# A change to a kernel

A Trainium2 kernel in raw Bass. Each change is traced through the code before it is run; then its result is given, and at the end why.

## The inputs

From the reference program:

~~~python
D_MODEL = 1024
BATCH = 1
SEQ = 256
DEPTH = 1
DEC_BATCH = 8
DEC_SEQ = 8
PAST_LEN = 2048
PAGE_SIZE = 128
LRU_WIDTH = D_MODEL
LRU_HEADS = 16
LRU_BLOCK = LRU_WIDTH // LRU_HEADS
LRU_C = 8.0
CONV_A_WIDTH = 4
SC_WIDTH = D_MODEL
CONV_B_WIDTH = 3
IN_WIDTH = 2 * LRU_WIDTH + 3 * SC_WIDTH + 2 * D_MODEL
N_EXPERTS = 32
TOP_K = 4
D_FF = D_MODEL
SWIGLU_LIMIT = 7.0
SWIGLU_ALPHA = 1.702
MOE_BLOCK = 128
LN_EPS = 1e-5
DEEPNORM_ALPHA = (2.0 * DEPTH) ** 0.25
DEEPNORM_BETA = (8.0 * DEPTH) ** -0.25
kernel_name = "hawk_shortconv_moe_deepnorm_step"
_drawn_inputs = setup_inputs
def setup_inputs(seed: int = 0) -> dict:
    key = jax.random.key(seed)
    ks = jax.random.split(key, 26)
    nrm = lambda k, shape, scale: scale * jax.random.normal(k, shape, jnp.float32)
    u = jax.random.uniform(ks[9], (DEPTH, LRU_WIDTH), jnp.float32, 0.9, 0.999)
    a0 = u ** (1.0 / LRU_C)
    lru_lambda = jnp.log(a0) - jnp.log1p(-a0)
    return {
        "x_prompt": nrm(ks[0], (BATCH, SEQ, D_MODEL), 1.0),
        "x_sample": nrm(ks[1], (DEC_BATCH, DEC_SEQ, D_MODEL), 1.0),
        "state_rglru_h": nrm(ks[2], (DEPTH, DEC_BATCH, LRU_WIDTH), 0.5),
        "state_rglru_conv": nrm(ks[3], (DEPTH, DEC_BATCH, CONV_A_WIDTH - 1, LRU_WIDTH), 1.0),
        "state_shortconv": nrm(ks[4], (DEPTH, DEC_BATCH, CONV_B_WIDTH - 1, SC_WIDTH), 1.0),
        "w_in": nrm(ks[5], (DEPTH, D_MODEL, IN_WIDTH), D_MODEL ** -0.5),
        "b_in": nrm(ks[6], (DEPTH, IN_WIDTH), 0.02),
        "conv_a_w": nrm(ks[7], (DEPTH, CONV_A_WIDTH, LRU_WIDTH), CONV_A_WIDTH ** -0.5),
        "conv_a_b": nrm(ks[8], (DEPTH, LRU_WIDTH), 0.02),
        "lru_wa": nrm(ks[10], (DEPTH, LRU_HEADS, LRU_BLOCK, LRU_BLOCK), LRU_BLOCK ** -0.5),
        "lru_ba": nrm(ks[11], (DEPTH, LRU_WIDTH), 0.02),
        "lru_wx": nrm(ks[12], (DEPTH, LRU_HEADS, LRU_BLOCK, LRU_BLOCK), LRU_BLOCK ** -0.5),
        "lru_bx": nrm(ks[13], (DEPTH, LRU_WIDTH), 0.02),
        "lru_lambda": lru_lambda,
        "conv_b_w": nrm(ks[14], (DEPTH, CONV_B_WIDTH, SC_WIDTH), CONV_B_WIDTH ** -0.5),
        "w_out": nrm(ks[15], (DEPTH, D_MODEL, D_MODEL), DEEPNORM_BETA * D_MODEL ** -0.5),
        "ln1_g": 1.0 + nrm(ks[16], (DEPTH, D_MODEL), 0.02),
        "ln1_b": nrm(ks[17], (DEPTH, D_MODEL), 0.02),
        "router_w": nrm(ks[18], (DEPTH, D_MODEL, N_EXPERTS), D_MODEL ** -0.5),
        "router_b": nrm(ks[19], (DEPTH, N_EXPERTS), 0.01),
        "w_gu": nrm(ks[20], (DEPTH, N_EXPERTS, D_MODEL, 2 * D_FF), D_MODEL ** -0.5),
        "b_gu": nrm(ks[21], (DEPTH, N_EXPERTS, 2 * D_FF), 0.02),
        "w_down": nrm(ks[22], (DEPTH, N_EXPERTS, D_FF, D_MODEL), DEEPNORM_BETA * D_FF ** -0.5),
        "b_down": nrm(ks[23], (DEPTH, N_EXPERTS, D_MODEL), 0.02),
        "ln2_g": 1.0 + nrm(ks[24], (DEPTH, D_MODEL), 0.02),
        "ln2_b": nrm(ks[25], (DEPTH, D_MODEL), 0.02),
    }
def setup_inputs(seed=0):
    import zlib
    import numpy as np
    out = dict(_drawn_inputs(seed))
    spreads = {}
    factors = {'lru_ba': 8.0,
     'lru_bx': 7.129,
     'router_b': 3.084,
     'b_gu': 8.0,
     'b_down': 6.379,
     'ln2_g': 2.85,
     'ln2_b': 2.807}
    for name, (base, spread) in spreads.items():
        noise = np.random.default_rng([zlib.crc32(name.encode()), seed]).standard_normal(out[name].shape)
        drawn = base * np.exp(spread * noise) if base else spread * noise
        out[name] = __import__('jax').numpy.asarray(drawn.astype(out[name].dtype))
    for name, factor in factors.items():
        out[name] = (out[name] * factor).astype(out[name].dtype)
    return out
~~~

## The kernel

This version passes the check below. Parts that the changes do not touch are left out, as marked.

~~~python
from contextlib import ExitStack
import concourse.bass as bass
from concourse import mybir
P = 128
D = 1024
KC = D // P
SEQ, DB, DS = 256, 8, 8
NS = DB * DS
T = SEQ + NS
TILES = [(0, P), (P, P), (2 * P, NS)]
IN_W = 7 * D
NP = 7 * KC
RING = 4
PB = 4
SLOTS, UNITS = 10, 6
WIDE = 4 * D
LOOP = 14
ALONE = (0, LOOP, LOOP + 2)
AHEAD = 3
NE, TOPK, FF = 32, 4, 1024
ROWS = 64
MAX_EXTRA = T * TOPK // ROWS
NB = (T + ROWS - 1) // ROWS
HALF = 512
ALPHA = 2.0 ** 0.25
EPS = 1e-5
LIMIT, SW_ALPHA = 7.0, 1.702
XA, GA, BG, CG, V, MA, MB = range(7)
ORDER = [XA, CG, V, GA, BG, MA, MB]
CAW, CAB, LBA, LBX, LAM, CBW, BIN = 0, 32, 40, 48, 56, 64, 88
NPRM = BIN + 7 * KC
ALU = mybir.AluOpType
ACT = mybir.ActivationFunctionType
AX_X = mybir.AxisListType.X
# ... lines 35 to 37 left out
U32 = mybir.dt.uint32
ds = bass.ds
XB, TB, CB = 2, 3, (4, 6, 4)
LAST_SUMS = ((1, 6), (0, 4), (2, 0))
T_ORDER = (2, 0, 1)
XT_BANK = {2: 5, 0: 0, 1: 2}
PREV, LIST = LOOP - 1, 24
class Chain:
    def __init__(self, eng, sem):
        self.eng, self.sem, self.n, self.off = eng, sem, 0, 0
    def __call__(self, ins):
        ins.then_inc(self.sem, 1)
        self.n += 1
        self.eng.wait_ge(self.sem, self.off + self.n)
def hybrid_layer(nc, x_prompt, x_sample, state_h, state_conv, state_sc, w_in, b_in, conv_a_w,
# ... lines 53 to 57 left out
    with ctx:
        def sb(name, shape, dt=F32):
            return ctx.enter_context(nc.sbuf_tensor(name, shape, dt))
        def sem(name):
            return ctx.enter_context(nc.semaphore(name))
        base = -(-nc.sbuf_base // 32) * 32
        size = (nc.sbuf_usable_end - base) // 32 * 32
        ctx.enter_context(nc.sbuf_tensor("arena", [P, size // 4], F32))
        slot = 4 * WIDE
        XT, X1 = SLOTS * slot, SLOTS * slot + 12 * D
        MID = X1 + 12 * D
        MID_SIZE = 10 * D
        at = [MID + MID_SIZE]
        def place(name, shape, offset, dt=F32):
            return nc.alloc_sbuf_tensor_at(name, shape, dt, offset=base + offset)
        def small_tile(name, shape, dt=F32):
            n = 4
            for d in shape[1:]:
                n *= d
            at[0] += -(-n // 32) * 32
            assert at[0] <= size, at[0] - size
            return place(name, shape, at[0] - -(-n // 32) * 32, dt)
# ... lines 80 to 86 left out
        def in_dsm(n):
            dat[0] += n
            assert dat[0] <= 2 * D
            return dsm[:, dat[0] - n:dat[0]]
# ... lines 91 to 109 left out
        xT = place("xT", [P, KC, T], MID)
# ... lines 111 to 116 left out
        upper = place("upper", [P, P], at[0] - 8 * T)
        ones = place("ones", [P, P], at[0] - 8 * T + 4 * P)
        rb = place("rb", [P, NE], at[0] - 8 * T + 8 * P)
        iota = small_tile("iota", [P, ROWS])[:, :]
        rw = small_tile("rw", [P, KC, NE])
        esel4 = place("esel4", [P, 2, 2, ROWS], at[0] - 4 * KC * NE, F32R)
        posm = small_tile("posm", [P, 3, NE])
        gate = small_tile("gate", [P, 3, NE])
        where4 = small_tile("where4", [P, 2, NE])
        row_at = small_tile("row_at", [P, NB + 1])
        shift = small_tile("shift", [P, NB + 1])[:, :]
        items = small_tile("items", [1, 2, LIST], I32)
# ... lines 129 to 131 left out
        small = small_tile("small", [P, 8])
        row_no = small_tile("row_no", [P, 1])
        PS = ctx.enter_context(nc.psum_tensor("PS", [P, 8, HALF], F32))
# ... lines 135 to 141 left out
        def halves(ap):
            return ap.rearrange("p (a n) -> p a n", a=2)
        def pr(t):
            return t[:, 0:SEQ]
        def sm(t):
            return t[:, SEQ:T].rearrange("p (b s) -> p b s", b=DB)
        mid = place("mid", [P, MID_SIZE // 4], MID)
        xg_sb, xgT_f = (mid[:, i * HALF:(i + 1) * HALF] for i in range(2))
        ys = place("ys", [P, 2, HALF], MID + 8 * HALF, F32R)
        def y_rows(a, low):
            first = ROWS * (a ^ low)
            return ys[first:first + ROWS, a, :]
# ... lines 154 to 161 left out
        pos4 = mid[:, 5 * HALF - 3 * P:5 * HALF].rearrange("p (t a h e) -> p t a h e", t=3, a=2, h=2)
        rat = [0]
        def route(n):
            rat[0] += n
            assert rat[0] <= D
            return x_tok[:, 2, rat[0] - n:rat[0]]
        lg = route(96).rearrange("p (t e) -> p t e", t=3)
        mask = route(96).rearrange("p (t e) -> p t e", t=3)
        cnt, ext, incl, excl = (route(32) for _ in range(4))
        top = route(24).rearrange("p (t k) -> p t k", t=3)
        idx = route(24).bitcast(U32).rearrange("p (t k) -> p t k", t=3)
        idf = route(24).rearrange("p (t k) -> p t k", t=3)
        ek = route(12).rearrange("p (t k) -> p t k", t=3)
        es = route(3)
        tab = route(64).rearrange("p (a e) -> p a e", a=2)
        hit, low = route(32), route(32)
        tabc = route(2)
        prf = route(12)
        oh4 = mid[:, 5 * HALF - 384:5 * HALF].rearrange("p (t k e) -> p t k e", t=3, k=TOPK)
        og4 = mid[:, 2 * HALF:2 * HALF + 384].rearrange("p (t k e) -> p t k e", t=3, k=TOPK)
        x_in = sem("x_in")
        prm_in, st_in, wab_in, misc_in, ln_in = (sem(n) for n in
                                                 ("prm_in", "st_in", "wab_in", "misc_in", "ln_in"))
# ... lines 185 to 190 left out
        const_ok, zero_ok, pool_own = sem("const_ok"), sem("zero_ok"), sem("pool_own")
# ... lines 192 to 202 left out
        x1_turned, x1T_ok, lg_done, lg_taken = (sem(n) for n in ("x1_turned", "x1T_ok", "lg_done", "lg_taken"))
        top_ok, exp_ok = sem("top_ok"), sem("exp_ok")
        mask_ok, rank_done, gate_ok = sem("mask_ok"), sem("rank_done"), sem("gate_ok")
        pos_ok, pos_turned, posT_ok = sem("pos_ok"), sem("pos_turned"), sem("posT_ok")
        g4_ok, gate_turned, gT_ok = sem("g4_ok"), sem("gate_turned"), sem("gT_ok")
        tab_ok, tab_done, items_ok = sem("tab_ok"), sem("tab_done"), sem("items_ok")
        oh_ok = sem("oh_ok")
        xg_done, xg_ok, tx_done, xgT_ok = (sem(n) for n in ("xg_done", "xg_ok", "tx_done", "xgT_ok"))
# ... lines 211 to 223 left out
        def landed(n, it):
            twice = 2 if (n - UNITS * LOOP) % SLOTS < 2 else 1
            return it * (16 * twice) + 16 * (n // SLOTS + 1 + (n % SLOTS < 4))
        def rows_in(i):
            return i + 1 if i < LOOP + 2 else i + 2
        @block.sync
        def _(sp):
            def load_piece(q):
                if q >= RING:
                    sp.wait_ge(lo_ok, q - RING + 1)
                col = ORDER[q % 7] * D + (q // 7) * P
                sp.dma_start(raw[:, q % RING], win_v[:, :, col:col + P]).then_inc(raw_in[q % RING], 16)
            def rows_of_unit(n, e):
                u, e = n % UNITS, ds(n // UNITS, 1) if e is None else ds(e, 1)
                if u < 4:
                    return 2, w_gu[0, e, 2 * u * P:2 * (u + 1) * P, :].rearrange("a (p j) n -> p (a j) n", j=2)
                u -= 4
                return 4, w_down[0, e, 4 * u * P:4 * (u + 1) * P, :].rearrange("a (p j) n -> p (a j) n", j=4)
            def load_unit(n, e=None):
                k, src = rows_of_unit(n, e)
                sp.dma_start(ring[:, n % SLOTS, :].rearrange("p (j n) -> p j n", j=k), src)\
                  .then_inc(unit_in[n % SLOTS], 16)
            def load_half(n, j):
                sp.dma_start(ring[:, n, j * 2 * D:(j + 1) * 2 * D], rows_of_unit(n, None)[1][:, j, :])\
                  .then_inc(unit_in[n], 16)
# ... lines 249 to 321 left out
            sp.wait_ge(used, n_more * (2 * UNITS) + (UNITS * NE - SLOTS + 1))
            sp.dma_start(ln2g, ln2_g[0:1, :].to_broadcast([P, D])).then_inc(ln2_in, 16)
            sp.dma_start(ln2b, ln2_b[0:1, :].to_broadcast([P, D])).then_inc(ln2_in, 16)
            for q, (t, _) in enumerate(LAST_SUMS):
                t0, n = TILES[t]
# ... lines 327 to 334 left out
        def _(pool):
            pool.memset(ident[:, :], 0.0).then_inc(pool_own, 1)
            pool.memset(upper[:, :], 1.0).then_inc(pool_own, 1)
            pool.memset(ones[:, :], 1.0).then_inc(const_ok, 1)
            pool.wait_ge(pool_own, 2)
            pool.affine_select(out=ident[:, :], in_=ident[:, :], compare_op=ALU.not_equal, fill=1.0,
                               base=0, pattern=[[-1, P]], channel_multiplier=1).then_inc(const_ok, 1)
            pool.affine_select(out=upper[:, :], in_=upper[:, :], compare_op=ALU.is_gt, fill=0.0,
                               base=0, pattern=[[1, P]], channel_multiplier=-1).then_inc(const_ok, 1)
            pool.memset(wab, 0.0).then_inc(zero_ok, 1)
            pool.iota(iota, pattern=[[1, ROWS]], base=0, channel_multiplier=0,
                      allow_small_or_imprecise_dtypes=True).then_inc(const_ok, 1)
            pool.iota(row_no[:, :], pattern=[[0, 1]], base=0, channel_multiplier=1,
                      allow_small_or_imprecise_dtypes=True).then_inc(const_ok, 1)
            for q, (t, _) in enumerate(LAST_SUMS[:2]):
                n = TILES[t][1]
                pool.wait_ge(scaled_ok, q + 1)
                pool.tensor_tensor(x1[0:n, t, :], x1[0:n, t, :], ln2g[0:n, :], ALU.mult).then_inc(pool_own, 1)
                pool.wait_ge(pool_own, q + 3)
                pool.tensor_tensor(x1[0:n, t, :], x1[0:n, t, :], ln2b[0:n, :], ALU.add).then_inc(out_ok, 1)
        @block.scalar
        def _(act):
            def split_high(q):
                act.wait_ge(raw_in[q % RING], 16 * (q // RING + 1))
                if q >= RING:
                    act.wait_ge(proj_done, q - RING + 1)
                act.activation(w_hi[:, q % RING], raw[:, q % RING], ACT.Copy).then_inc(hi_ok, 1)
# ... lines 362 to 410 left out
            def turned(q):
                t0, n = TILES[T_ORDER[q]]
                act.wait_ge(x1_turned, q + 1)
                b = XT_BANK[T_ORDER[q]]
                if n == P:
                    src = PS[:, b:b + 2, :].rearrange("p a (k m) -> p (a k) m", m=P)
                else:
                    src = PS[:, b, :].rearrange("p (k m) -> p k m", m=n)
                act.activation(xT[:, :, t0:t0 + n], src, ACT.Copy).then_inc(x1T_ok, 1)
            act.wait_ge(wout_done, 1)
            act.activation(x1[0:NS, 2, HALF:D], PS[64:64 + NS, 4, :], ACT.Copy).then_inc(shifted, 1)
            for q, t in enumerate(T_ORDER):
                n = TILES[t][1]
# ... lines 424 to 436 left out
                           (sc_sample[0].rearrange("b j d -> (b j) d"), 16)):
                act.dma_start(dst, so_rows[row:row + n, :]).then_inc(so_out, 16)
                row += n
            act.wait_ge(top_ok, 1)
            act.activation(ek, ek, ACT.Exp).then_inc(exp_ok, 1)
            def take_xg(count):
                act.wait_ge(xg_done, count)
                act.activation(xg_sb, PS[:, XB, :], ACT.Copy).then_inc(xg_ok, 1)
            def take_xgT(count):
                act.wait_ge(tx_done, count)
                act.activation(xgT_f, PS[:, TB, :], ACT.Copy).then_inc(xgT_ok, 1)
            take_xg(1)
            take_xgT(1)
# ... lines 450 to 453 left out
            def one_expert(i, it):
                act.wait_ge(gm_ok, 2 * it + (i + 1))
                act.activation(th, gm, ACT.Tanh, scale=SW_ALPHA / 2).then_inc(th_ok, 1)
                if i + 1 < NE:
                    take_xg(2 * it + (rows_in(i) + 1))
                act.wait_ge(ht_done, 2 * it + (i + 1))
                act.activation(hT_f, PS[:, TB, :], ACT.Copy, scale=0.5).then_inc(hT_ok, 1)
                if i + 1 < NE:
                    take_xgT(2 * it + (rows_in(i) + 1))
                act.wait_ge(used, 2 * UNITS * it + UNITS * (i + 1))
                for a in range(2):
                    act.activation(y_rows(a, 0), PS[64 * a:64 * a + 64, XB, :], ACT.Copy).then_inc(yhi_ok, 1)
# ... lines 466 to 488 left out
        def _(pe):
            mm = pe.matmul
            def keep_busy(n, bank):
                for _ in range(n):
                    mm(PS[:, bank, 0:P], ones[:, :], ones[:, :], start=True, stop=True)
# ... lines 494 to 512 left out
            with pe.Fori(0, KC // PB) as g:
                for q in range(7 * PB):
# ... lines 515 to 524 left out
                    if j == 6:
# ... lines 526 to 528 left out
                        for a in range(2):
                            mm(PS[:, 6 + a, 0:T], wcur[:, a, :], xc, start=True, stop=True).then_inc(gates_done, 1)
            pe.wait_ge(proj_taken, KC + 7 * KC)
            def project(t, a, ks):
                t0, n = TILES[t]
                out = PS[64 * a:64 * a + n, 4, :] if t == 2 else PS[0:n, 2 * t + a, :]
                for k in ks:
                    last = mm(out, mixT[:, k, t0:t0 + n], slot_out[:, k // 2, k % 2, a * HALF:(a + 1) * HALF],
                              start=(k == 0), stop=(k == KC - 1))
                return last
# ... lines 539 to 551 left out
            def turn_x1(q):
                n = TILES[T_ORDER[q]][1]
                pe.wait_ge(x1_ok, q + 1)
                for k in range(KC):
                    b = XT_BANK[T_ORDER[q]] + (k * n) // HALF
                    o = (k * n) % HALF
                    last = pe.transpose(PS[:, b, o:o + n], x1[0:n, T_ORDER[q], k * P:(k + 1) * P], ident[0:n, 0:n])
                last.then_inc(x1_turned, 1)
            def logits(q):
                t = T_ORDER[q]
                t0, n = TILES[t]
                pe.wait_ge(x1T_ok, q + 1)
                for k in range(KC):
                    last = mm(PS[0:n, 4, t * NE:(t + 1) * NE], xT[:, k, t0:t0 + n], rw[:, k, :],
                              start=(k == 0), stop=(k == KC - 1))
                return last
            pe.wait_ge(misc_in, 32)
            turn_x1(0)
            turn_x1(1)
            pe.wait_ge(gates_taken, 2 + 2 * KC)
            for k in range(KC):
                last = pe.transpose(PS[0:54, 6 + k // 4, (k % 4) * P:(k % 4 + 1) * P], so[:, k, :], ident[:, :])
            last.then_inc(so_turned, 1)
            logits(0)
            logits(1)
            keep_busy(3, 1)
            turn_x1(2)
            keep_busy(2, 1)
            logits(2).then_inc(lg_done, 1)
            keep_busy(12, 1)
            pe.wait_ge(mask_ok, 1)
            for t in range(4):
                terms = [(ones, u) for u in range(min(t, 3))] + ([(upper, t)] if t < 3 else [])
                for q, (m, u) in enumerate(terms):
                    last = mm(PS[:, 5, t * NE:(t + 1) * NE], m[:, :], mask[:, u, :],
                              start=(q == 0), stop=(q == len(terms) - 1))
            last.then_inc(rank_done, 1)
            pe.wait_ge(so_ok, 1)
            def gather(count):
                pe.wait_ge(oh_ok, count)
                for t, (t0, n) in enumerate(TILES):
                    for a in range(2):
                        last = mm(PS[64 * a:64 * a + 64, XB, :], onehot[0:n, t, :],
                                  x1[0:n, t, a * HALF:(a + 1) * HALF], start=(t == 0), stop=(t == 2))
                last.then_inc(xg_done, 1)
            def turn_x(src, done):
                for v in range(2):
                    for j in range(2):
                        last = pe.transpose(PS[:, TB, (2 * v + j) * P:(2 * v + j + 1) * P],
                                            src[:, 2 * P * v + j:2 * P * (v + 1):2], ident[:, :])
                last.then_inc(done, 1)
            def turn_h(src, done):
                for j in range(4):
                    last = pe.transpose(PS[:, TB, j * P:(j + 1) * P], src[:, j:HALF:4], ident[:, :])
                last.then_inc(done, 1)
            def combine(t, par, bank):
                t0, n = TILES[t]
                for a in range(2):
                    last = mm(PS[0:n, bank + a, :], onehotT[:, par, t0:t0 + n], ys[:, a, :], start=True, stop=True)
                last.then_inc(c_done, 1)
            keep_busy(6, 1)
            gather(1)
            pe.wait_ge(g4_ok, 1)
            for t, (t0, n) in enumerate(TILES):
# ... lines 616 to 628 left out
            def unit(n, it):
                pe.wait_ge(unit_in[n % SLOTS], landed(n, it))
                return ring[:, n % SLOTS, :]
            def chosen(par):
                return esel4[:, par].rearrange("p a r -> p (a r)")
            def add_bias(par):
                for b in range(2):
                    mm(PS[:, b, :], chosen(par), bias4[:, b, :], start=True, stop=False)
            def gated_bias(t, bank):
                t0, n = TILES[t]
                for a in range(2):
                    rows = slice(64 * a, 64 * a + 64)
                    mm(PS[0:n, bank + a, :], gT_hi[rows, t0:t0 + n], bias4[rows, 2, :], start=True, stop=False)
                    last = mm(PS[0:n, bank + a, :], gT_lo[rows, t0:t0 + n], bias4[rows, 2, :], start=False, stop=True)
                last.then_inc(c_done, 1)
            def one_expert(i, it):
                s, n = i % 2, UNITS * i
                def sum_up(t):
                    if i == 0:
                        gated_bias(t, CB[t])
                    else:
                        combine(t, 1 - s, CB[t])
                pe.wait_ge(xgT_ok, 2 * it + rows_in(i))
                if i in ALONE:
                    add_bias(s)
                for u in range(4):
                    w = unit(n + u, it)
                    for j in range(2):
                        for b in range(2):
# ... lines 658 to 662 left out
                if i == 0:
                    pe.wait_ge(posT_ok, 1)
                mm(PS[:, TB, 0:T], chosen(s), posT4[:, :], start=True, stop=True).then_inc(spread_done, 1)
                if i > 0:
                    pe.wait_ge(ylo_ok, 2 * it + i)
# ... lines 668 to 679 left out
                if i + 1 < NE:
                    if i + 1 not in ALONE:
                        add_bias(1 - s)
                    pe.wait_ge(xg_ok, 2 * it + (rows_in(i) + 1))
                    pe.wait_ge(hT_ok, 2 * it + (i + 1))
                    turn_x(xg_sb, tx_done)
# ... lines 686 to 705 left out
            gather(2 * n_more + rows_in(LOOP + 2))
            pe.wait_ge(xg_ok, 2 * n_more + rows_in(LOOP + 2))
            turn_x(xg_sb, tx_done)
            for i in range(LOOP + 2, NE):
# ... lines 710 to 715 left out
        def _(dve):
# ... lines 717 to 719 left out
            def split_low(q):
                dve.wait_ge(hi_ok, q + 1)
                dve.tensor_tensor(w_lo[:, q % RING], raw[:, q % RING], w_hi[:, q % RING].bitcast(F32),
                                  ALU.subtract).then_inc(lo_ok, 1)
            split_low(0)
            for k in range(KC):
                dve.wait_ge(proj_taken, k + 1)
                dve.tensor_tensor(x_lo[:, k, :], PS[:, k % 6, 0:T], x_hi[:, k, :].bitcast(F32), ALU.subtract)\
# ... lines 728 to 734 left out
            link(dve.tensor_scalar(q, lam, -1.0, None, ALU.mult))
            dve.tensor_tensor(ab, lam, q, ALU.max).then_inc(prm_ok, 1)
            link(dve.tensor_scalar(sp2, q, 0.0, None, ALU.max))
            split_low(2)
# ... lines 739 to 747 left out
            link(dve.scalar_tensor_tensor(out=q, in0=q, scalar=2.0, in1=sp2, op0=ALU.mult, op1=ALU.add))
            dve.tensor_scalar(sp2, q, 2.0, None, ALU.mult).then_inc(prm_ok, 1)
            dve.wait_ge(gates_taken, 2)
            dve.memset(small[:, :], 0.0).then_inc(block_ok, 1)
            def par(col, c):
                return prm[:, ds(c + col, 1)]
            def stt(out, in0, scalar, in1, op0, op1):
                return dve.scalar_tensor_tensor(out=out, in0=in0, scalar=scalar, in1=in1, op0=op0, op1=op1)
            dve.wait_ge(wab_in, 64)
            split_low(3)
            for c in range(KC):
                def ahead(j):
                    if 7 * c + j < NP:
                        split_low(7 * c + j)
                def taken(j):
                    dve.wait_ge(proj_taken, c * 7 + (KC + j))
                def state(lo, n):
                    return stT[:, ds(c, 1), lo:lo + n].rearrange("p a r -> p (a r)")
                def rows_of(lo, n):
                    return so[:, ds(c, 1), lo:lo + n].rearrange("p a r -> p (a r)")
                def by_seq(ap, j):
                    return ap.rearrange("p (b j) -> p b j", j=j)
# ... lines 770 to 828 left out
            def statistics(t, n, src, h):
                link(dve.bn_stats(stat[0:n, t, h, :], src[:, h, :]))
            def normalise(t, n, src, count, g, b):
                link(dve.bn_aggr(mv[0:n, t, 0:2], stat[0:n, t, :, :]))
                dve.tensor_scalar(mv[0:n, t, 2:3], mv[0:n, t, 1:2], (4 if count < 3 else 1) * EPS, None, ALU.add)\
                   .then_inc(var_ok, 1)
                dve.wait_ge(var_ok, count + 1)
                if b is not None:
                    stt(halves(x1[0:n, t, :]), src, mv[0:n, t, 0:1], halves(g[0:n, :]), ALU.subtract, ALU.mult)
                dve.wait_ge(std_ok, count + 1)
                v, r, w = (mv[0:n, t, k:k + 1] for k in (2, 4, 5))
                link(dve.reciprocal(r, mv[0:n, t, 3:4]))
                link(stt(w, r, v, r, ALU.mult, ALU.mult))
                link(dve.tensor_scalar(w, w, -0.5, 1.5, ALU.mult, ALU.add))
                link(dve.tensor_tensor(r, r, w, ALU.mult))
                if b is None:
                    return stt(mv[0:n, t, 6:7], mv[0:n, t, 0:1], -1.0, r, ALU.mult, ALU.mult)
                return stt(x1[0:n, t, :], x1[0:n, t, :], r, b[0:n, :], ALU.mult, ALU.add)
            dve.wait_ge(ln_in, 32)
            for q, t in enumerate(T_ORDER):
                n = TILES[t][1]
                for h in range(2):
                    dve.wait_ge(wout_done, 1 if t == 2 else 2 * t + 2 + h)
                    cols = slice(h * HALF, (h + 1) * HALF)
                    if t == 2 and h == 1:
# ... lines 854 to 858 left out
                    statistics(t, n, halves(x1[0:n, t, :]), h)
                normalise(t, n, halves(x1[0:n, t, :]), q, ln_g, ln_b).then_inc(x1_ok, 1)
            dve.wait_ge(wout_done, 5)
            dve.memset(lg[:, 2, :], 0.0)
            dve.memset(items[0:1, :, :], 0.0).then_inc(zero_ok, 1)
            id4 = ident[:, :].rearrange("p (a h e) -> p a h e", a=2, h=2)
            dve.tensor_tensor(where4[:, :, :], id4[:, :, 0, :], id4[:, :, 1, :], ALU.add)
            link(dve.tensor_scalar(shift, iota[:, 0:NB + 1], float(ROWS), None, ALU.mult))
            for a in range(2):
                rows = slice(a * ROWS, (a + 1) * ROWS)
                dve.tensor_scalar(row_at[rows, :], shift[rows, :], row_no[rows, 0:1], float(-a * ROWS),
                                  ALU.add, ALU.add)
            dve.wait_ge(zero_ok, 2)
            dve.tensor_copy(items[0:1, 0, 0:3], iota[0:1, PREV:PREV + 3])
            dve.wait_ge(lg_done, 1)
            dve.wait_ge(misc_in, 32)
            dve.wait_ge(x1_ok, 3)
            dve.tensor_tensor(lg[:, 0:2, :], PS[:, 4, 0:2 * NE].rearrange("p (t e) -> p t e", t=2),
                              rb[:, :].unsqueeze(1).to_broadcast([P, 2, NE]), ALU.add)
            link(dve.tensor_copy(small[:, 0:1], ones[:, 0:1]))
            link(dve.tensor_tensor(lg[0:NS, 2, :], PS[0:NS, 4, 2 * NE:3 * NE], rb[0:NS, :], ALU.add))
            for t in range(3):
                last = dve.max(top[:, t, :], lg[:, t, :])
            link(last)
            for t in range(3):
                last = dve.max_index(idx[:, t, :], top[:, t, :], lg[:, t, :])
            link(last)
            dve.tensor_copy(idf, idx)
            dve.tensor_tensor(ek, top[:, :, 0:TOPK], top[:, :, 0:1].to_broadcast([P, 3, TOPK]), ALU.subtract)\
               .then_inc(top_ok, 1)
            dve.wait_ge(top_ok, 1)
            for t in range(3):
                last = dve.tensor_tensor(oh4[:, t], iota[:, 0:NE].unsqueeze(1).to_broadcast([P, TOPK, NE]),
                                         idf[:, t, 0:TOPK].unsqueeze(2).to_broadcast([P, TOPK, NE]), ALU.is_equal)
            link(last)
            link(dve.tensor_reduce(mask, oh4.rearrange("p t k e -> p t e k"), AX_X, ALU.add))
            dve.memset(mask[NS:P, 2, :], 0.0).then_inc(mask_ok, 1)
            dve.wait_ge(exp_ok, 1)
            link(dve.tensor_reduce(es, ek, AX_X, ALU.add))
            link(dve.reciprocal(es, es))
            link(dve.tensor_tensor(ek, ek, es.unsqueeze(2).to_broadcast([P, 3, TOPK]), ALU.mult))
            for t in range(3):
                last = dve.tensor_tensor(og4[:, t], oh4[:, t],
                                         ek[:, t, :].unsqueeze(2).to_broadcast([P, TOPK, NE]), ALU.mult)
            link(last)
            link(dve.tensor_reduce(gate[:, :, :], og4.rearrange("p t k e -> p t e k"), AX_X, ALU.add))
            dve.memset(gate[NS:P, 2, :], 0.0).then_inc(gate_ok, 1)
            dve.wait_ge(gate_ok, 1)
            dve.memset(pos4, 0.0)
            dve.wait_ge(rank_done, 1)
            dve.tensor_copy(cnt, PS[:, 5, 3 * NE:4 * NE])
            link(stt(posm[:, :, :], PS[:, 5, 0:3 * NE].rearrange("p (t e) -> p t e", t=3), 1.0, mask, ALU.add, ALU.mult))
            link(dve.tensor_scalar(posm[:, :, :], posm[:, :, :], -1.0, None, ALU.add))
            def pick(par, e, b=None):
                for t in range(3):
                    if b is None:
                        dve.tensor_scalar(onehot[:, t, :], iota, posm[:, t, e:e + 1], None, ALU.is_equal)
                    else:
                        dve.tensor_scalar(onehot[:, t, :], iota, shift[:, ds(b, 1)], posm[:, t, ds(e, 1)],
                                          ALU.add, ALU.is_equal)
                dve.tensor_copy(esel4[:, par], where4[:, :, ds(e, 1)].to_broadcast([P, 2, ROWS])).then_inc(oh_ok, 1)
            pick(0, 0)
            for h in range(2):
                last = dve.tensor_copy(pos4[:, :, h, 0, :], posm[:, :, :])
            last.then_inc(pos_ok, 1)
            dve.tensor_copy(gate4, gate[:, :, :].unsqueeze(2).to_broadcast([P, 3, 4, NE])).then_inc(g4_ok, 1)
            link(dve.tensor_scalar(ext, cnt, float(ROWS), None, ALU.is_gt))
            for b in range(2, NB):
                link(stt(ext, cnt, float(b * ROWS), ext, ALU.is_gt, ALU.add))
            link(dve.tensor_tensor_scan(incl, ones[:, 0:NE], ext, 0.0, ALU.mult, ALU.add))
# ... lines 929 to 932 left out
            link(stt(low, excl, row_no[:, 0:1], hit, ALU.subtract, ALU.mult))
            link(stt(tab[:, 1, :], hit, float(NB - 1), low, ALU.mult, ALU.add))
            dve.tensor_reduce(tabc, tab, AX_X, ALU.add).then_inc(tab_ok, 1)
            link(dve.tensor_scalar(prf[0:1, 0:10], iota[0:1, 0:20:2], incl[0:1, NE - 1:NE], None, ALU.is_lt))
            link(dve.tensor_reduce(prf[0:1, 10:11], prf[0:1, 0:10], AX_X, ALU.add))
            dve.tensor_scalar(pairs[0:1, 0:1], prf[0:1, 10:11], 1.0, None, ALU.add)
            dve.tensor_copy(pairs[0:1, 1:2], prf[0:1, 10:11])
            dve.wait_ge(tab_done, 1)
            dve.tensor_copy(items[0:1, 0, 3:LIST], PS[0:1, 5, 128:128 + LIST - 3])
            dve.tensor_scalar(items[0:1, 1, 3:LIST], PS[0:1, 5, 128 + NE:128 + NE + LIST - 3], -1.0, float(NB),
                              ALU.mult, ALU.add).then_inc(items_ok, 1)
            def add(t, e, count, bank):
                n = TILES[t][1]
                dve.wait_ge(c_done, count)
                return stt(halves(y_acc[0:n, t, :]), PS[0:n, bank:bank + 2, :], gate[0:n, t, ds(e, 1)],
                           halves(y_acc[0:n, t, :]), ALU.mult, ALU.add)
            def listed(i):
                return dve.value_load(items[0:1, 0, ds(i, 1)], min_val=0, max_val=NE - 1)
            def part(i):
                return dve.value_load(items[0:1, 1, ds(i, 1)], min_val=0, max_val=NB)
            def begin(t, count, bank):
                n = TILES[t][1]
                dve.wait_ge(c_done, count)
                return stt(halves(y_acc[0:n, t, :]), halves(x1[0:n, t, :]), ALPHA, PS[0:n, bank:bank + 2, :],
                           ALU.mult, ALU.add)
            def low_part(count):
                for a in range(2):
                    dve.wait_ge(yhi_ok, count * 2 + (a - 1))
                    last = dve.tensor_tensor(y_rows(a, 1), PS[64 * a:64 * a + 64, XB, :], y_rows(a, 0).bitcast(F32),
                                             ALU.subtract)
                last.then_inc(ylo_ok, 1)
            def one_expert(i, it, before, row, following):
# ... lines 965 to 971 left out
                if i + 1 < NE:
                    dve.wait_ge(xg_done, 2 * it + rows_in(i))
                    pick(1 - s, *following)
                dve.wait_ge(used, 2 * UNITS * it + (UNITS * i + 4))
                dve.tensor_scalar(gm, gm, LIMIT, None, ALU.min).then_inc(gm_ok, 1)
                link(dve.tensor_scalar(up, up, LIMIT, -LIMIT, ALU.min, ALU.max))
                dve.wait_ge(spread_done, 2 * it + (i + 1))
                dve.tensor_scalar(onehotT[:, s, :], PS[:, TB, 0:T], row, None, ALU.is_equal).then_inc(ohT_ok, 1)
                dve.wait_ge(th_ok, 2 * it + (i + 1))
                link(stt(th, th, 1.0, gm, ALU.add, ALU.mult))
                stt(th, up, 1.0, th, ALU.add, ALU.mult).then_inc(h_ok, 1)
                if i == 0:
                    dve.wait_ge(so_out, 96)
# ... lines 985 to 1022 left out
_INS = ["x_prompt", "x_sample", "state_rglru_h", "state_rglru_conv", "state_shortconv", "w_in", "b_in", "conv_a_w",
        "conv_a_b", "lru_wa", "lru_ba", "lru_wx", "lru_bx", "lru_lambda", "conv_b_w", "w_out", "ln1_g", "ln1_b",
        "router_w", "router_b", "w_gu", "b_gu", "w_down", "b_down", "ln2_g", "ln2_b"]
_OUTS = [(1, SEQ, D), (DB, DS, D), (1, 1, D), (1, 1, 3, D), (1, 1, 2, D), (1, DB, D), (1, DB, 3, D), (1, DB, 2, D)]
def kernel(**inputs):
# ... lines 1028 to 1033 left out
    for name in _INS:
        a = _np.ascontiguousarray(inputs[name])
        arrays[f"in_{name}"] = a
        args.append(nc.dram_tensor(f"in_{name}", a.shape, _mybir.dt.from_np(a.dtype), kind="ExternalInput").ap())
    for i, shape in enumerate(_OUTS):
        args.append(nc.dram_tensor(f"out_{i}", shape, _mybir.dt.float32, kind="ExternalOutput").ap())
# ... lines 1040 to 1043 left out
~~~

## The check

Each version is built for the chip and then run in the instruction-level simulator with its race detector on. The run must end, and the outputs must be finite and agree with the reference within bounds. A version can fail by a data race, a semaphore race, a deadlock, NaN or inf, wrong values, a read of memory that it has not written, or a refusal by the build. The simulator fills memory that was never written with NaN and refuses most reads of bytes that still belong to an earlier tile.

## Change 1, to the kernel above

~~~diff
--- before.py
+++ after.py
@@ -42,6 +42,7 @@
 T_ORDER = (2, 0, 1)
 XT_BANK = {2: 5, 0: 0, 1: 2}
 PREV, LIST = LOOP - 1, 24
+LOWEST, HIGHEST = -3.0e38, 3.0e38
 class Chain:
     def __init__(self, eng, sem):
         self.eng, self.sem, self.n, self.off = eng, sem, 0, 0
@@ -117,6 +118,8 @@
         upper = place("upper", [P, P], at[0] - 8 * T)
         ones = place("ones", [P, P], at[0] - 8 * T + 4 * P)
         rb = place("rb", [P, NE], at[0] - 8 * T + 8 * P)
+        upper_r = place("upper_r", [P, P], at[0] - 8 * T + 8 * P + 4 * NE, F32R)
+        ones_r = place("ones_r", [P, P], at[0] - 8 * T + 12 * P + 4 * NE, F32R)
         iota = small_tile("iota", [P, ROWS])[:, :]
         rw = small_tile("rw", [P, KC, NE])
         esel4 = place("esel4", [P, 2, 2, ROWS], at[0] - 4 * KC * NE, F32R)
@@ -165,20 +168,19 @@
             rat[0] += n
             assert rat[0] <= D
             return x_tok[:, 2, rat[0] - n:rat[0]]
-        lg = route(96).rearrange("p (t e) -> p t e", t=3)
-        mask = route(96).rearrange("p (t e) -> p t e", t=3)
-        cnt, ext, incl, excl = (route(32) for _ in range(4))
+        lg = route(120).rearrange("p (t e) -> p t e", t=3)
+        left = route(120).rearrange("p (t e) -> p t e", t=3)
+        route(96)
+        mask = place("mask", [P, 3, NE], XT + 8 * D + 4 * (rat[0] - 96), F32R)
+        mask_f = mask[:, :, :].bitcast(F32)
+        ext, incl, excl = (route(32) for _ in range(3))
         top = route(24).rearrange("p (t k) -> p t k", t=3)
-        idx = route(24).bitcast(U32).rearrange("p (t k) -> p t k", t=3)
-        idf = route(24).rearrange("p (t k) -> p t k", t=3)
-        ek = route(12).rearrange("p (t k) -> p t k", t=3)
+        ek = route(96).rearrange("p (t e) -> p t e", t=3)
         es = route(3)
         tab = route(64).rearrange("p (a e) -> p a e", a=2)
         hit, low = route(32), route(32)
         tabc = route(2)
         prf = route(12)
-        oh4 = mid[:, 5 * HALF - 384:5 * HALF].rearrange("p (t k e) -> p t k e", t=3, k=TOPK)
-        og4 = mid[:, 2 * HALF:2 * HALF + 384].rearrange("p (t k e) -> p t k e", t=3, k=TOPK)
         x_in = sem("x_in")
         prm_in, st_in, wab_in, misc_in, ln_in = (sem(n) for n in
                                                  ("prm_in", "st_in", "wab_in", "misc_in", "ln_in"))
@@ -203,6 +205,7 @@
         x1_turned, x1T_ok, lg_done, lg_taken = (sem(n) for n in ("x1_turned", "x1T_ok", "lg_done", "lg_taken"))
         top_ok, exp_ok = sem("top_ok"), sem("exp_ok")
         mask_ok, rank_done, gate_ok = sem("mask_ok"), sem("rank_done"), sem("gate_ok")
+        consts_r, cnt_done = sem("consts_r"), sem("cnt_done")
         pos_ok, pos_turned, posT_ok = sem("pos_ok"), sem("pos_turned"), sem("posT_ok")
         g4_ok, gate_turned, gT_ok = sem("g4_ok"), sem("gate_turned"), sem("gT_ok")
         tab_ok, tab_done, items_ok = sem("tab_ok"), sem("tab_done"), sem("items_ok")
@@ -342,7 +345,7 @@
             pool.affine_select(out=upper[:, :], in_=upper[:, :], compare_op=ALU.is_gt, fill=0.0,
                                base=0, pattern=[[1, P]], channel_multiplier=-1).then_inc(const_ok, 1)
             pool.memset(wab, 0.0).then_inc(zero_ok, 1)
-            pool.iota(iota, pattern=[[1, ROWS]], base=0, channel_multiplier=0,
+            pool.iota(iota, pattern=[[1, ROWS]], base=1, channel_multiplier=0,
                       allow_small_or_imprecise_dtypes=True).then_inc(const_ok, 1)
             pool.iota(row_no[:, :], pattern=[[0, 1]], base=0, channel_multiplier=1,
                       allow_small_or_imprecise_dtypes=True).then_inc(const_ok, 1)
@@ -560,10 +563,13 @@
             def logits(q):
                 t = T_ORDER[q]
                 t0, n = TILES[t]
+                out = PS[0:n, 4, t * NE:(t + 1) * NE]
+                mm(out, ones[0:1, 0:n], rb[0:1, :], start=True, stop=False)
+                if q == 2:
+                    keep_busy(2, 1)
                 pe.wait_ge(x1T_ok, q + 1)
                 for k in range(KC):
-                    last = mm(PS[0:n, 4, t * NE:(t + 1) * NE], xT[:, k, t0:t0 + n], rw[:, k, :],
-                              start=(k == 0), stop=(k == KC - 1))
+                    last = mm(out, xT[:, k, t0:t0 + n], rw[:, k, :], start=False, stop=(k == KC - 1))
                 return last
             pe.wait_ge(misc_in, 32)
             turn_x1(0)
@@ -576,16 +582,17 @@
             logits(1)
             keep_busy(3, 1)
             turn_x1(2)
-            keep_busy(2, 1)
             logits(2).then_inc(lg_done, 1)
             keep_busy(12, 1)
             pe.wait_ge(mask_ok, 1)
-            for t in range(4):
-                terms = [(ones, u) for u in range(min(t, 3))] + ([(upper, t)] if t < 3 else [])
-                for q, (m, u) in enumerate(terms):
-                    last = mm(PS[:, 5, t * NE:(t + 1) * NE], m[:, :], mask[:, u, :],
-                              start=(q == 0), stop=(q == len(terms) - 1))
-            last.then_inc(rank_done, 1)
+            pe.wait_ge(consts_r, 1)
+            mm(PS[:, 5, 0:3 * NE], upper_r[:, :], mask[:, :, :].rearrange("p t e -> p (t e)"), start=True, stop=False)
+            mm(PS[:, 5, NE:3 * NE], ones_r[:, :], mask[:, 0:2, :].rearrange("p t e -> p (t e)"),
+               start=False, stop=False)
+            mm(PS[:, 5, 2 * NE:3 * NE], ones_r[:, :], mask[:, 0, :], start=False, stop=True).then_inc(rank_done, 1)
+            for t in range(3):
+                last = mm(PS[:, 5, 3 * NE:4 * NE], ones_r[:, :], mask[:, t, :], start=(t == 0), stop=(t == 2))
+            last.then_inc(cnt_done, 1)
             pe.wait_ge(so_ok, 1)
             def gather(count):
                 pe.wait_ge(oh_ok, count)
@@ -609,7 +616,7 @@
                 for a in range(2):
                     last = mm(PS[0:n, bank + a, :], onehotT[:, par, t0:t0 + n], ys[:, a, :], start=True, stop=True)
                 last.then_inc(c_done, 1)
-            keep_busy(6, 1)
+            keep_busy(3, 1)
             gather(1)
             pe.wait_ge(g4_ok, 1)
             for t, (t0, n) in enumerate(TILES):
@@ -648,9 +655,9 @@
                         gated_bias(t, CB[t])
                     else:
                         combine(t, 1 - s, CB[t])
-                pe.wait_ge(xgT_ok, 2 * it + rows_in(i))
                 if i in ALONE:
                     add_bias(s)
+                pe.wait_ge(xgT_ok, 2 * it + rows_in(i))
                 for u in range(4):
                     w = unit(n + u, it)
                     for j in range(2):
@@ -721,6 +728,9 @@
                 dve.wait_ge(hi_ok, q + 1)
                 dve.tensor_tensor(w_lo[:, q % RING], raw[:, q % RING], w_hi[:, q % RING].bitcast(F32),
                                   ALU.subtract).then_inc(lo_ok, 1)
+            dve.wait_ge(const_ok, 3)
+            dve.tensor_copy(upper_r[:, :], upper[:, :])
+            dve.tensor_copy(ones_r[:, :], ones[:, :]).then_inc(consts_r, 1)
             split_low(0)
             for k in range(KC):
                 dve.wait_ge(proj_taken, k + 1)
@@ -859,56 +869,38 @@
                     statistics(t, n, halves(x1[0:n, t, :]), h)
                 normalise(t, n, halves(x1[0:n, t, :]), q, ln_g, ln_b).then_inc(x1_ok, 1)
             dve.wait_ge(wout_done, 5)
-            dve.memset(lg[:, 2, :], 0.0)
+            dve.memset(lg[:, :, NE:], LOWEST)
+            dve.memset(pos4, 0.0)
             dve.memset(items[0:1, :, :], 0.0).then_inc(zero_ok, 1)
             id4 = ident[:, :].rearrange("p (a h e) -> p a h e", a=2, h=2)
             dve.tensor_tensor(where4[:, :, :], id4[:, :, 0, :], id4[:, :, 1, :], ALU.add)
-            link(dve.tensor_scalar(shift, iota[:, 0:NB + 1], float(ROWS), None, ALU.mult))
+            link(dve.tensor_scalar(shift, iota[:, 0:NB + 1], -1.0, float(ROWS), ALU.add, ALU.mult))
             for a in range(2):
                 rows = slice(a * ROWS, (a + 1) * ROWS)
-                dve.tensor_scalar(row_at[rows, :], shift[rows, :], row_no[rows, 0:1], float(-a * ROWS),
+                dve.tensor_scalar(row_at[rows, :], shift[rows, :], row_no[rows, 0:1], float(1 - a * ROWS),
                                   ALU.add, ALU.add)
             dve.wait_ge(zero_ok, 2)
-            dve.tensor_copy(items[0:1, 0, 0:3], iota[0:1, PREV:PREV + 3])
+            dve.tensor_copy(items[0:1, 0, 0:3], iota[0:1, PREV - 1:PREV + 2])
             dve.wait_ge(lg_done, 1)
-            dve.wait_ge(misc_in, 32)
             dve.wait_ge(x1_ok, 3)
-            dve.tensor_tensor(lg[:, 0:2, :], PS[:, 4, 0:2 * NE].rearrange("p (t e) -> p t e", t=2),
-                              rb[:, :].unsqueeze(1).to_broadcast([P, 2, NE]), ALU.add)
-            link(dve.tensor_copy(small[:, 0:1], ones[:, 0:1]))
-            link(dve.tensor_tensor(lg[0:NS, 2, :], PS[0:NS, 4, 2 * NE:3 * NE], rb[0:NS, :], ALU.add))
+            link(dve.tensor_copy(lg[:, :, 0:NE], PS[:, 4, 0:3 * NE].rearrange("p (t e) -> p t e", t=3)))
             for t in range(3):
-                last = dve.max(top[:, t, :], lg[:, t, :])
+                last = dve.max(top[:, t, :], lg[:, t, 0:NE])
             link(last)
+            dve.tensor_tensor(ek, lg[:, :, 0:NE], top[:, :, 0:1].to_broadcast([P, 3, NE]), ALU.subtract)\
+               .then_inc(top_ok, 1)
+            link(dve.memset(top[:, :, TOPK:], LOWEST))
             for t in range(3):
-                last = dve.max_index(idx[:, t, :], top[:, t, :], lg[:, t, :])
+                last = dve.match_replace(left[:, t, :], top[:, t, :], lg[:, t, :], HIGHEST)
             link(last)
-            dve.tensor_copy(idf, idx)
-            dve.tensor_tensor(ek, top[:, :, 0:TOPK], top[:, :, 0:1].to_broadcast([P, 3, TOPK]), ALU.subtract)\
-               .then_inc(top_ok, 1)
-            dve.wait_ge(top_ok, 1)
-            for t in range(3):
-                last = dve.tensor_tensor(oh4[:, t], iota[:, 0:NE].unsqueeze(1).to_broadcast([P, TOPK, NE]),
-                                         idf[:, t, 0:TOPK].unsqueeze(2).to_broadcast([P, TOPK, NE]), ALU.is_equal)
-            link(last)
-            link(dve.tensor_reduce(mask, oh4.rearrange("p t k e -> p t e k"), AX_X, ALU.add))
-            dve.memset(mask[NS:P, 2, :], 0.0).then_inc(mask_ok, 1)
+            link(dve.tensor_tensor(mask[:, :, :], left[:, :, 0:NE], lg[:, :, 0:NE], ALU.is_gt))
+            dve.memset(mask_f[NS:P, 2, :], 0.0).then_inc(mask_ok, 1)
+            dve.wait_ge(mask_ok, 1)
             dve.wait_ge(exp_ok, 1)
+            link(dve.tensor_tensor(ek, ek, mask_f, ALU.mult))
             link(dve.tensor_reduce(es, ek, AX_X, ALU.add))
-            link(dve.reciprocal(es, es))
-            link(dve.tensor_tensor(ek, ek, es.unsqueeze(2).to_broadcast([P, 3, TOPK]), ALU.mult))
-            for t in range(3):
-                last = dve.tensor_tensor(og4[:, t], oh4[:, t],
-                                         ek[:, t, :].unsqueeze(2).to_broadcast([P, TOPK, NE]), ALU.mult)
-            link(last)
-            link(dve.tensor_reduce(gate[:, :, :], og4.rearrange("p t k e -> p t e k"), AX_X, ALU.add))
-            dve.memset(gate[NS:P, 2, :], 0.0).then_inc(gate_ok, 1)
-            dve.wait_ge(gate_ok, 1)
-            dve.memset(pos4, 0.0)
             dve.wait_ge(rank_done, 1)
-            dve.tensor_copy(cnt, PS[:, 5, 3 * NE:4 * NE])
-            link(stt(posm[:, :, :], PS[:, 5, 0:3 * NE].rearrange("p (t e) -> p t e", t=3), 1.0, mask, ALU.add, ALU.mult))
-            link(dve.tensor_scalar(posm[:, :, :], posm[:, :, :], -1.0, None, ALU.add))
+            link(stt(posm[:, :, :], PS[:, 5, 0:3 * NE].rearrange("p (t e) -> p t e", t=3), 1.0, mask_f, ALU.add, ALU.mult))
             def pick(par, e, b=None):
                 for t in range(3):
                     if b is None:
@@ -921,7 +913,12 @@
             for h in range(2):
                 last = dve.tensor_copy(pos4[:, :, h, 0, :], posm[:, :, :])
             last.then_inc(pos_ok, 1)
+            link(dve.reciprocal(es, es))
+            dve.tensor_tensor(gate[:, :, :], ek, es.unsqueeze(2).to_broadcast([P, 3, NE]), ALU.mult).then_inc(gate_ok, 1)
+            dve.wait_ge(gate_ok, 1)
             dve.tensor_copy(gate4, gate[:, :, :].unsqueeze(2).to_broadcast([P, 3, 4, NE])).then_inc(g4_ok, 1)
+            dve.wait_ge(cnt_done, 1)
+            cnt = PS[:, 5, 3 * NE:4 * NE]
             link(dve.tensor_scalar(ext, cnt, float(ROWS), None, ALU.is_gt))
             for b in range(2, NB):
                 link(stt(ext, cnt, float(b * ROWS), ext, ALU.is_gt, ALU.add))
@@ -933,12 +930,12 @@
             link(stt(low, excl, row_no[:, 0:1], hit, ALU.subtract, ALU.mult))
             link(stt(tab[:, 1, :], hit, float(NB - 1), low, ALU.mult, ALU.add))
             dve.tensor_reduce(tabc, tab, AX_X, ALU.add).then_inc(tab_ok, 1)
-            link(dve.tensor_scalar(prf[0:1, 0:10], iota[0:1, 0:20:2], incl[0:1, NE - 1:NE], None, ALU.is_lt))
+            link(dve.tensor_scalar(prf[0:1, 0:10], iota[0:1, 0:20:2], incl[0:1, NE - 1:NE], None, ALU.is_le))
             link(dve.tensor_reduce(prf[0:1, 10:11], prf[0:1, 0:10], AX_X, ALU.add))
             dve.tensor_scalar(pairs[0:1, 0:1], prf[0:1, 10:11], 1.0, None, ALU.add)
             dve.tensor_copy(pairs[0:1, 1:2], prf[0:1, 10:11])
             dve.wait_ge(tab_done, 1)
-            dve.tensor_copy(items[0:1, 0, 3:LIST], PS[0:1, 5, 128:128 + LIST - 3])
+            dve.tensor_scalar(items[0:1, 0, 3:LIST], PS[0:1, 5, 128:128 + LIST - 3], -1.0, 0.0, ALU.add, ALU.max)
             dve.tensor_scalar(items[0:1, 1, 3:LIST], PS[0:1, 5, 128 + NE:128 + NE + LIST - 3], -1.0, float(NB),
                               ALU.mult, ALU.add).then_inc(items_ok, 1)
             def add(t, e, count, bank):
~~~

### Trace

1. The hunks, in order.
   - LOWEST and HIGHEST are added.
   - `upper_r` and `ones_r` (F32R) are placed after `rb`.
   - `lg` widens to 40 columns per tile. `left` is new, and `mask` becomes a placed F32R tile with the view `mask_f`. `cnt`, `idx`, `idf`, `oh4` and `og4` go.
   - Semaphores `consts_r` and `cnt_done` are added.
   - `iota` starts at 1.
   - `logits` begins with a bias matmul in bank 4, and a `keep_busy` moves.
   - The rank matmuls in bank 5 are regrouped, with the counts separate under `cnt_done`.
   - `keep_busy(6, 1)` becomes 3, and `add_bias` moves before the `xgT_ok` wait.
   - DVE copies the constants at its start.
   - The routing block is rewritten with `match_replace`. The `pos4` memset moves up, the gate memset goes, and `reciprocal` moves down.
   - The table code is adjusted to the shifted `iota`.

2. Constants. The region is 8T = 2560 bytes. `upper` takes 0-512, `ones` 512-1024, `rb` 1024-1152, `upper_r` 1152-1664 and `ones_r` 1664-2176, so all fit. The tile underneath is in left-out lines. DVE waits `const_ok` 3; Pool issues five increments, and which three come first matters. The memset of `ones` and the two `affine_select` precede the iotas in Pool's queue. The Trainium skill's GPSIMD page says the cores are not mutually ordered, but completion joins all eight, so the queue's completions are taken as arriving in that order. `upper` and `ones` are then complete before the copies, and `consts_r` 1 is waited by PE.

3. Route space. `lg` is 0-120, `left` 120-240, `mask` 240-336. The placed address is `XT + 8 * D + 4 * (336 - 96)`, that is column 240 of row 2, if `x_tok` begins at XT (its line is left out). The rest ends at 697, below 1024. No overlap appears.

4. `iota` from 1. `shift` uses (iota-1)*64, so 0, 64, and so on. `posm` is now (rank+1)*mask, so a token's first position is 1 and unselected is 0, which no `iota` value equals. `row_at` adds 1, matching. `items` 0:3 takes iota[12:15] = 13, 14, 15, as before. `prf` with `is_le` on iota+1 equals `is_lt` on the old values. The list gains -1 and a floor at 0. These agree.

5. Logits. Does the bias matmul in bank 4 overtake readers of the `wout` result there? `turn_x1(0)` waits `x1_ok` 1, which follows DVE's statistics and the `shifted` copy for tile 2, and sits earlier on PE. Three groups share the bank, but each ends before the next `start=True`, and `keep_busy` writes bank 1. The sums are right.

6. DVE then reads `PS[:, 4, 0:3 * NE]` over 128 partitions, although tile 2 wrote only 0:64 of columns 64:96. Partitions 64:128 were written by `project(2, 1, ...)` into `PS[64:128, 4, :]`, so the values there are old but finite. `mask_f[NS:P, 2, :]` zeroes their effect in the mask.

7. `match_replace`: `top` holds four logits and four LOWEST. The four LOWEST match pad columns 32:40 and the four logits match their own columns. `left > lg` is 1 on exactly four experts. The pads were memset before, and `link` orders each step.

8. The moved `dve.memset(pos4, 0.0)`. Which bytes are these? `mid` is placed at MID with 5 * HALF = 2560 floats, and `pos4` is floats 2176 to 2559. `xT = place("xT", [P, KC, T], MID)` is 8 * 320 = 2560 floats at the same offset. Float 2176 is 6 * 320 + 256, so `pos4` is `xT[:, 6, 256:320]` and all of `xT[:, 7, :]`.

9. Who uses those `xT` bytes at that time? ACT writes them in `turned`: `act.activation(xT[:, :, t0:t0 + n], src, ACT.Copy)` after `x1_turned` q+1. PE reads them in `logits` after `x1T_ok` q+1, up to `lg_done`. The memset stands after `dve.wait_ge(wout_done, 5)` and before `dve.wait_ge(lg_done, 1)`. Its last earlier wait on another engine's progress comes from the `normalise` loop (`std_ok`, `wout_done`), none of which follows `turned` or the logits.

10. By hand for q=2 (tile 1): DVE posts `x1_ok` 3 and goes to the memset. PE only then starts `turn_x1(2)`, ACT copies tile 1 into `xT[:, 7, 128:256]`, and PE reads it. Memset and copy write the same bytes with no wait between them. For q=1 (tile 0), logits may still be reading `xT[:, 7, 0:128]` while the memset zeroes it. Before the change the memset followed `gate_ok`, and `oh4` at the same place followed `lg_done`; that order is now gone. The race is open on every schedule. In the likely order ACT also overwrites the zeros, so some of the h=1 halves of `pos4` would hold stale `xT`.

11. Bank 5. `rank_done` rises on the third rank matmul, and PE at once issues three count matmuls into `PS[:, 5, 3 * NE:4 * NE]`. DVE after `rank_done` reads `PS[:, 5, 0:3 * NE]`, while `cnt_done` is waited only later. The Trainium skill's PSUM page says a TensorE write and a VectorE read of one bank and quadrant at once collide, disjoint columns included. This is a second unordered pair.

12. Gate. For tile 2, rows 64:128, `ek * mask_f` is 0, so `es` is 0, `reciprocal` gives inf and 0 * inf gives NaN in `gate[NS:P, 2, :]`. The memset that covered these rows is removed. Printed later readers use `gate[0:n]`; the transposes are in left-out lines. This comes later than steps 9 and 11.

13. `add_bias` before the `xgT_ok` wait writes banks 0 and 1 for i = 0, 14, 16. Whether those banks are already drained depends partly on left-out lines, so it is not judged.

14. Weighing: the `pos4` memset over live `xT` is unordered against ACT writes and PE reads on any schedule, and it is met before the bank 5 pair and before the NaN rows. Wrong logits would be a consequence, but the race detector is expected to report first. The forecast is a data race.

Verdict before the run: it fails with a data race (chance of passing: 4 in 100).

### Result

The version failed with a data race.

~~~text
RaceCondition: Single-core race (core 0)
WRITE(mid_88) without proper synchronization with prior op READ(xT_62) which is PE instruction #1498, but this WRITE is only synchronized with PE instructions through #1474.
Prior Instruction I-2909 :  PE Matmult out=[dt.float32@PS_set+2112:[[4096, 64], [1, 32]]] in=[dt.float32@rw_74_set+192:[[256, 128], [1, 32]], dt.float32@xT_62_set+2176:[[2560, 128], [1, 64]]] start_tensor_calc=False stop_tensor_calc=False tile_size=(128, 64) tile_position=(0, 0) 
Current Instruction I-6818 : DVE Memset out=[dt.float32@mid_88_set+2176:[[2560, 128], [1, 384]]] mode=Const constant=0 
~~~

## Trying a fix

Steps 8 to 10 found it: Memset `mid_88`+2176, 384 floats, meets PE #1498's read of `xT_62`+2176 (k=6, tile 2); DVE's synchronization reaches #1474. The memset must follow `lg_done`. Steps 11 and 12 give two further slips, cured by an earlier `cnt_done` wait and nonzero `es`.

~~~diff
--- before.py
+++ after.py
@@ -871,5 +871,4 @@
             dve.wait_ge(wout_done, 5)
             dve.memset(lg[:, :, NE:], LOWEST)
-            dve.memset(pos4, 0.0)
             dve.memset(items[0:1, :, :], 0.0).then_inc(zero_ok, 1)
             id4 = ident[:, :].rearrange("p (a h e) -> p a h e", a=2, h=2)
@@ -884,4 +883,5 @@
             dve.wait_ge(lg_done, 1)
             dve.wait_ge(x1_ok, 3)
+            dve.memset(pos4, 0.0)
             link(dve.tensor_copy(lg[:, :, 0:NE], PS[:, 4, 0:3 * NE].rearrange("p (t e) -> p t e", t=3)))
             for t in range(3):
@@ -900,5 +900,7 @@
             link(dve.tensor_tensor(ek, ek, mask_f, ALU.mult))
             link(dve.tensor_reduce(es, ek, AX_X, ALU.add))
+            link(dve.memset(es[NS:P, 2:3], 1.0))
             dve.wait_ge(rank_done, 1)
+            dve.wait_ge(cnt_done, 1)
             link(stt(posm[:, :, :], PS[:, 5, 0:3 * NE].rearrange("p (t e) -> p t e", t=3), 1.0, mask_f, ALU.add, ALU.mult))
             def pick(par, e, b=None):
@@ -918,5 +920,4 @@
             dve.wait_ge(gate_ok, 1)
             dve.tensor_copy(gate4, gate[:, :, :].unsqueeze(2).to_broadcast([P, 3, 4, NE])).then_inc(g4_ok, 1)
-            dve.wait_ge(cnt_done, 1)
             cnt = PS[:, 5, 3 * NE:4 * NE]
             link(dve.tensor_scalar(ext, cnt, float(ROWS), None, ALU.is_gt))
~~~

`lg_done` follows every logits read of `xT`, and those reads follow ACT's copies through `x1T_ok`, so the moved memset is ordered after both. The count matmuls wait for nothing from DVE after `mask_ok`, so the earlier `cnt_done` wait cannot deadlock. The padding rows of `gate` become 0 times 1. Risks remain where printed code ends: later PE writes to bank 5 while `cnt` is read there, the tile under `ones_r`, and the early `add_bias`. A pass is more likely than not. Chance of passing: 77 in 100.

The patched version passed the check.

The run confirms the moved memset; it tested neither the `cnt_done` wait nor the `es` memset alone, and the patched version was not run on a chip. The patch cures the race. It gives up clearing `pos4` during the logits and, with `cnt_done` first, starting `posm` while the counts run; the `rank_done` wait is now redundant. Whether later PE work meets the direct `cnt` reads in bank 5 rests on left-out lines.

## Why change 1 failed

The deciding rule is in the code and the message: when different engines use the same bytes under two names, the last use under the old name must be ordered before the first write under the new one, directly or through a chain of waits. Before the change the memset stood after `gate_ok`, itself behind `lg_done`. The Trainium skill's architecture page calls unsynced access to the same memory a real hazard, so a chip could get zeros in the logits' inputs.

The trace in hindsight. The trace's forecast was right. Step 8's overlap and step 9's missing wait decided it. Step 10 walks tiles 1 and 0 only; the reported read is of tile 2, inside the span that step 8 gave.

Step 9 is likely false in "none of which follows `turned` or the logits". Counting PE instructions back from #1498 without the waits, #1474 is the last transpose of `turn_x1(0)`, so a `std_ok` wait likely follows `turned(0)`. ACT's lines there are left out, and the missing order with the logits stands.

Steps 11 and 12 name a bank 5 pair and NaN gate rows. The patched version mends both, but no run tested either alone, so the pass does not show that the check would have reported them. Step 12 is false in "Printed later readers use `gate[0:n]`": the printed copy into `gate4` reads `gate[:, :, :]`, the NaN rows included. Steps 2 (Pool completions "taken as arriving in that order"), 5 and 13 lean on a guess or left-out lines.

To carry over. When a memset is moved earlier to a buffer placed over another, convert both views to offsets and check that a wait on the old name's last reader and writer still precedes the new position.
